# A change to a kernel

A Trainium2 kernel in raw Bass. Each change is traced through the code before it is run; then its result is given, and at the end why.

## The inputs

From the reference program:

~~~python
D_MODEL = 1024
BATCH = 1
SEQ = 512
DEPTH = 1
GDN_HEADS = 4
GDN_HEAD_DIM = 128
GDN_WIDTH = GDN_HEADS * GDN_HEAD_DIM
CONV_WIDTH = 4
CHUNK = 64
SWA_HEADS = 8
SWA_HEAD_DIM = 64
SWA_WIDTH = SWA_HEADS * SWA_HEAD_DIM
DILATED_PATTERNS = ((128, 1), (512, 4), (2048, 16))
NUM_BUCKETS = 32
MAX_DISTANCE = 2048
MIX_WIDTH = GDN_WIDTH + SWA_WIDTH
IN_SIZES = (GDN_WIDTH, GDN_WIDTH, GDN_WIDTH, GDN_WIDTH, GDN_HEADS, GDN_HEADS,
            SWA_WIDTH, SWA_WIDTH, SWA_WIDTH)
IN_COLS = sum(IN_SIZES)
D_FF = ((-(-8 * D_MODEL // 3)) + 255) // 256 * 256
RMS_EPS = 1e-6
DEPTH_2 = 2
GRID_W = 64
CTX_LEN = 256
HEAD_DIM = 64
Q_BLOCK = 128
ROPE_THETA = 10000.0
EPS = 1e-6
MIX_HALF = D_MODEL // 2
NA_HEADS = MIX_HALF // HEAD_DIM
NA_WIN_R = 8
NA_WIN_C = 16
DA_VDIM = 2 * HEAD_DIM
DA_HEADS = MIX_HALF // DA_VDIM
GQA_Q_HEADS = MIX_HALF // HEAD_DIM
GQA_KV_HEADS = GQA_Q_HEADS // 4
HY_WIDTH = MIX_HALF
HY_EMB_DIM = 33
HY_FILTER_ORDER = 64
HY_FAST_DECAY = 0.3
def setup_inputs(seed=0):
    out = dict(first_inputs(seed))
    for name, value in second_inputs(seed + 1).items():
        if name != "x":
            out[name + "_2"] = value
    return out
def setup_inputs(seed=0):
    import zlib
    import numpy as np
    out = dict(_drawn_inputs(seed))
    spreads = {}
    factors = {'ffn_conv_b_2': 7.279,
     'na_q_gain_2': 8.0,
     'na_k_gain_2': 8.0,
     'na_rpb_2': 64.0,
     'da_q_gain_2': 8.0,
     'da_k_gain_2': 8.0,
     'da_lambda_q1_2': 6.789,
     'da_lambda_k1_2': 5.757,
     'da_lambda_q2_2': 8.0,
     'da_lambda_k2_2': 8.0,
     'da_subln_gain_2': 4.798,
     'gqa_q_gain_2': 8.0,
     'gqa_k_gain_2': 8.0,
     'hy_conv_b_2': 4.462,
     'hy_b2_2': 2.732,
     'hy_freq_2': 8.0}
    for name, (base, spread) in spreads.items():
        noise = np.random.default_rng([zlib.crc32(name.encode()), seed]).standard_normal(out[name].shape)
        drawn = base * np.exp(spread * noise) if base else spread * noise
        out[name] = jnp.asarray(drawn.astype(out[name].dtype))
    for name, factor in factors.items():
        out[name] = (out[name] * factor).astype(out[name].dtype)
    return out
~~~

## The kernel

This version passes the check below. Parts that the changes do not touch are left out, as marked.

~~~python
import concourse.bass as bass
import numpy as np
from concourse import mybir
from concourse.alu_op_type import AluOpType as ALU
from contextlib import ExitStack
F32 = mybir.dt.float32
R32 = mybir.dt.float32r
ACT = mybir.ActivationFunctionType
AX = mybir.AxisListType
P = 128
D = 1024
DT = D // P
S = 512
CTX = 256
T = S + CTX
# ... lines 16 to 18 left out
HD = 64
CHUNK = 64
PAIRS = S // P
# ... lines 22 to 24 left out
GRID_W = 64
WIN_R, WIN_C = 8, 16
EMB, ORDER = 33, 64
BUCKETS = 32
MASKED = -1.0e30
# ... lines 30 to 36 left out
SLOTS = 4
SPLITS = 2
CHUNKS = ((0, 6), (6, 8), (14, 8))
FFN_UNITS = 2 * FT + DT * len(CHUNKS)
LINE = 640
# ... lines 42 to 79 left out
FIRST = {}
UNITS = 0
for _name, _n in STREAM:
    FIRST[_name] = UNITS
    UNITS += _n
ADA = 6 * DT
class Serial:
    def __init__(self, eng, own):
        self.eng, self.own, self.n, self.at, self.per = eng, own, 0, None, 0
    def enter(self, at, per):
        self.at, self.per, self.begin = at, per, self.n
# ... lines 91 to 93 left out
        self.at = None
def link(e, ins):
    e.n += 1
    ins.then_inc(e.own, 1)
    e.eng.wait_ge(e.own, e.n if e.at is None else e.at * e.per + (e.n - e.per))
class Core:
    def __init__(self, nc, ctx, dram):
        self.nc, self.ctx, self.dram = nc, ctx, dram
        self.at = nc.sbuf_base + (-nc.sbuf_base) % 32
# ... lines 103 to 108 left out
        self.mix = self.mix_flat.rearrange("p (t n) -> p t n", t=DT)
        self.mix_lo = self.over(mix_at, "mix_lo", DT * T, R32).rearrange("p (t n) -> p t n", t=DT)
        big_at = self.at
        self.big = self.place("big", 16384)
# ... lines 113 to 120 left out
        self.probs = self.place("probs", 2 * T).rearrange("p (s n) -> p s n", s=2)
        self.params = self.place("params", NPARAM)
        self.eps = self.par("eps")
        ada_at = self.at
# ... lines 125 to 127 left out
        levels_at = max(self.at, ada_at + 4 * (5 * D - CCOL["levels"][1]))
        self.at = levels_at + (-levels_at) % 32
# ... lines 130 to 135 stand in the diff
        self.small = self.place("small", 128)
        self.ps = ctx.enter_context(nc.psum_tensor("ps", [P, 8 * 512], F32))
        self.sems = {}
        self.slot_landed = [self.sem(f"slot_landed_{i}") for i in range(SLOTS)]
        self.unit_done = self.sem("unit_done")
# ... lines 141 to 151 left out
    def over(self, at, name, cols, dtype=F32):
        return self.nc.alloc_sbuf_tensor_at(name, [P, cols], dtype, offset=at)[:, :]
# ... lines 154 to 157 left out
    def sem(self, name):
        if name not in self.sems:
            self.sems[name] = self.ctx.enter_context(self.nc.semaphore(name))
        return self.sems[name]
    def bank(self, b, n=512, off=0):
        return self.ps[:, b * 512 + off:b * 512 + off + n]
# ... lines 164 to 173 left out
    def const(self, name, i=0, n=None):
        return self.consts[:, CCOL[name][0] + i:CCOL[name][0] + i + (n or P)]
# ... lines 176 to 178 left out
    def slot_ready(self, eng, u, loop=None):
        more = 0 if loop is None else loop[0] * (16 * loop[1] // SLOTS)
# ... lines 181 to 184 left out
def split_ahead(k, s, upto):
    upto = min(upto, UNITS)
    for u in range(k.u_next, upto):
        k.slot_ready(s.eng, u)
        if u >= SPLITS:
            s.eng.wait_ge(k.unit_done, u - SPLITS + 1)
        s.eng.copy(k.w_hi[:, u % SPLITS, :], k.ring[:, u % SLOTS, :]).then_inc(k.hi_done, 1)
    k.u_next = max(k.u_next, upto)
# ... lines 193 to 196 left out
def unit_products(k, pe, buf, slot, hi, lo, blocks, widths, ready=None):
# ... lines 198 to 207 left out
def dense_tensor(k, pe, name, tiles, hi, lo, widths, evac, ready=None, nbuf=4, behind=None):
# ... lines 209 to 217 left out
    per = D // width
# ... lines 219 to 234 left out
    for _ in range(times):
# ... lines 236 to 238 left out
    return sum(1 if other in GATHERED else DT for other in NORMS[:norms_before(name)])
def gathered_before(name):
    return (DT - 1) * GATHERED.index(name)
def norm_square(k, s, name, t, src, n, sq=None):
# ... lines 243 to 259 left out
        ins = s.eng.activation(k.small[:, 96:96 + n // P], k.bank(6, n // P), ACT.Sqrt, bias=k.eps)
    else:
        ins = s.eng.activation(k.rstd[:, 0:n], k.ps[:, 6 * 512:6 * 512 + n], ACT.Sqrt, bias=k.eps)
# ... lines 263 to 268 left out
    last = pe.matmul(k.bank(6), k.const("ones_d"), sq[:, t % 2, 0:S], start=t == 0, stop=t == DT - 1)
    if n > S:
        last = pe.matmul(k.bank(7, n - S), k.const("ones_d"), sq[:, t % 2, S:n], start=t == 0, stop=t == DT - 1)
# ... lines 272 to 278 left out
        last = pe.matmul(k.bank(6, 1, b), sq[:, 0, b * P:(b + 1) * P], k.const("ones_d")[:, 0:1], start=True, stop=True)
# ... lines 280 to 282 left out
        last = pe.matmul(k.ps[:, 2048 + b * P:2048 + (b + 1) * P], k.small[:, 104 + b:105 + b].broadcast_to([P, P]),
                         k.const("ident"), start=True, stop=True)
# ... lines 285 to 309 left out
    def lower(t):
        v.eng.wait_ge(k.sem("norm_hi"), c0 + t + 1)
        v.eng.tensor_tensor(lo[:, t, 0:n], bufs[t % 3], k.h_hi[:, t, 0:n].bitcast(F32), ALU.subtract)\
            .then_inc(k.sem("norm_lo"), 1)
        v.eng.wait_ge(k.sem("norm_lo"), c0 + t + 1)
# ... lines 315 to 332 left out
    def __init__(self, k, name, tiles, values, units, width, dst, before, rotated_before, jobs):
        self.k, self.name, self.tiles, self.values, self.units = k, name, tiles, values, units
        self.width, self.dst, self.b, self.r, self.jobs = width, dst, before, rotated_before, jobs
        self.evac = k.sem(name + "_evac")
        self.squares, self.summed = k.sem("head_squares"), k.sem("head_summed")
        self.rooted, self.normed = k.sem("head_rooted"), k.sem("head_normed")
        self.swapped, self.rotated = k.sem("head_swapped"), k.sem("head_rotated")
        n, slots = tiles, [[] for _ in range(max(tiles + units, len(jobs)) + 3)]
        rotates = jobs[0][5]
        for i in range(1, n):
            if rotates and i >= 2:
                slots[i].append(("turn", i - 2, 4))
            slots[i].append(("norm", i - 1, None))
        if rotates:
            slots[n] += [("turn", n - 2, 6)]
            slots[n + 1] += [("norm", n - 1, None)]
            slots[n + 2] += [("turn", n - 1, 6)]
        else:
            for j in range(n - 1, len(jobs)):
                slots[n + (j - n + 1) // 2].append(("norm", j, None))
        self.slots = slots
# ... lines 354 to 423 left out
    def vector(self, v):
        k, n = self.k, self.tiles
        for events in self.slots:
            for what, j, bank in events:
                x, _, gain, _, _, _ = self.jobs[j]
                size = x.shape[-1]
                if what == "norm":
                    v.eng.wait_ge(self.rooted, self.b + j + 1)
                    if j < n:
                        v.eng.wait_ge(self.evac, j + 1)
                    link(v, v.eng.reciprocal(k.rstd[:, 0:size], k.probs[:, j % 2, 0:size]))
                    v.eng.scalar_tensor_tensor(x, x, gain, k.rstd[:, 0:size], ALU.mult, ALU.mult).then_inc(self.normed, 1)
                    v.eng.wait_ge(self.normed, self.b + j + 1)
                else:
                    v.eng.wait_ge(self.swapped, self.r + j + 1)
                    link(v, v.eng.tensor_tensor(k.probs_t[:, 0:S], k.bank(bank), k.const("sin", 0, S), ALU.mult))
                    link(v, v.eng.tensor_tensor(x[:, 0:S], x[:, 0:S], k.const("cos", 0, S), ALU.mult))
                    v.eng.tensor_tensor(x[:, 0:S], x[:, 0:S], k.probs_t[:, 0:S], ALU.add).then_inc(self.rotated, 1)
                    v.eng.wait_ge(self.rotated, self.r + j + 1)
        v.eng.wait_ge(k.unit_done, FIRST[self.values] + self.units)
        for b in range(3):
            link(v, v.eng.tensor_copy(self.dst[:, b, :], k.bank(b, self.width)))
class Attention:
    def __init__(self, k, before, products_before, items):
        self.k, self.b, self.items = k, before, items
        self.scores, self.maxed, self.exps = k.sem("att_scores"), k.sem("att_maxed"), k.sem("att_exps")
        self.normed, self.turned, self.copied = k.sem("att_normed"), k.sem("att_turned"), k.sem("att_copied")
        self.summed, self.stored = k.sem("att_summed"), k.sem("att_stored")
        self.m, n = [], products_before
        for it in items:
            self.m.append(n)
            n += not it["open"]
    def tensor(self, pe, bias_loaded=None):
        k, N = self.k, len(self.items)
# ... lines 458 to 490 left out
    def vector(self, v, between=None):
        k, N = self.k, len(self.items)
        for i in range(N + 3):
# ... lines 494 to 501 left out
            if 1 <= i <= N:
# ... lines 503 to 508 left out
                    link(v, v.eng.tensor_tensor(k.small[:, 8 + j:9 + j], k.small[:, 8 + j:9 + j], it["factor"], ALU.mult))
                if it["adds"]:
                    ins = v.eng.scalar_tensor_tensor(pr, pr, k.small[:, 8 + j:9 + j], k.turns[(i - 2) % 3][:, 0:n],
                                                     ALU.mult, ALU.add)
                else:
                    ins = v.eng.tensor_scalar(pr, pr, k.small[:, 8 + j:9 + j], None, ALU.mult)
                ins.then_inc(self.normed, 1)
                v.eng.wait_ge(self.normed, self.b + i)
            if i >= 3 and not self.items[i - 3]["open"]:
                it, m = self.items[i - 3], self.m[i - 3]
                v.eng.wait_ge(self.summed, m + 1)
                v.eng.tensor_copy(it["out"], k.bank(6 + m % 2, P)[it["rows"]]).then_inc(self.stored, 1)
                v.eng.wait_ge(self.stored, m + 1)
    def scalar(self, s):
        k, N = self.k, len(self.items)
        for i in range(N + 2):
            if i >= 2 and not self.items[i - 2]["open"]:
                n = P * len(self.items[i - 2]["values"])
                m = self.m[i - 2]
                s.eng.wait_ge(self.turned, m + 1)
                if m >= self.m[0] + 1:
                    s.eng.wait_ge(self.summed, m)
                s.eng.copy(k.probs_t[:, 0:n], k.ps[:, 2048:2048 + n]).then_inc(self.copied, 1)
            if i < N:
                n = P * len(self.items[i]["values"])
                s.eng.wait_ge(self.maxed, self.b + i + 1)
                if i >= 3:
                    if self.items[i - 3]["open"]:
                        s.eng.wait_ge(self.normed, self.b + i - 1)
                    else:
                        s.eng.wait_ge(self.turned, self.m[i - 3] + 1)
# ... lines 540 to 545 stand in the diff
    def lower(t):
        v.eng.wait_ge(k.sem("norm_hi"), c0 + t + 1)
        v.eng.tensor_tensor(lo[:, t, 0:S], k.sq[:, t % 2, 0:S], k.h_hi[:, t, 0:S].bitcast(F32),
                            ALU.subtract).then_inc(k.sem("norm_lo"), 1)
        v.eng.wait_ge(k.sem("norm_lo"), c0 + t + 1)
# ... lines 551 to 557 left out
def plain_norm_scalar(k, s, name):
    norm_root(k, s, name, S)
    c0 = DT * LOWERED.index(name)
    for t in range(DT):
        s.eng.wait_ge(k.sem("norm_scaled"), c0 + t + 1)
        s.eng.copy(k.h_hi[:, t, 0:S], k.sq[:, t % 2, 0:S]).then_inc(k.sem("norm_hi"), 1)
MIXES = ["mix1", "mix_e", "mix_o"]
def mix_split_scalar(k, s, name, n):
    for t in range(DT):
        s.eng.copy(k.h_hi[:, t, 0:n], k.mix[:, t, 0:n]).then_inc(k.sem("mix_hi"), 1)
def mix_split_vector(k, v, name, n):
    c0 = DT * MIXES.index(name)
    for t in range(DT):
        v.eng.wait_ge(k.sem("mix_hi"), c0 + t + 1)
        v.eng.tensor_tensor(k.mix_lo[:, t, 0:n], k.mix[:, t, 0:n], k.h_hi[:, t, 0:n].bitcast(F32), ALU.subtract)\
            .then_inc(k.sem("mix_lower"), 1)
def post_norm_vector(k, v, name, m, gain):
    rstd = norm_rstd(k, v, name, S)
    for t in range(DT):
# ... lines 577 to 590 stand in the diff
        v.eng.wait_ge(k.unit_done, FIRST[name] + j + 1)
        for q, (a, b) in enumerate(parts):
            base = 1024 * (j % 3)
            ins = v.eng.scalar_tensor_tensor(k.x[:, j, a:b], k.ps[:, base + a:base + b], k.mod[:, layer, 16 + j, q:q + 1],
                                             k.x[:, j, a:b], ALU.mult, ALU.add)
            if q == len(parts) - 1:
                ins.then_inc(evac, 1)
                v.eng.wait_ge(evac, j + 1)
# ... lines 599 to 603 left out
class Ffn:
    def __init__(self, k, name, layer, n, ada, norm, total=None):
        self.k, self.name, self.layer, self.n, self.total = k, name, layer, n, total
        self.parts = ((0, S), (S, n)) if n > S else ((0, S),)
        self.u0, self.ada, self.norm = FIRST[name], ada, norm
        self.lin, self.act, self.taps = k.sem(name + "_lin"), k.sem(name + "_act"), k.sem(name + "_taps")
        self.hidden, self.upper, self.ready = k.sem(name + "_hidden"), k.sem(name + "_upper"), k.sem(name + "_ready")
        self.added = k.sem(name + "_added")
        if layer is not None:
            self.w, self.b = COL[f"ffn_w{layer}"][0], COL[f"ffn_b{layer}"][0]
# ... lines 614 to 617 left out
    def ada_load(self, s, n, it=0):
        if self.ada is None or n >= ADA:
            return
        k, at = self.k, ADA * self.ada + n
# ... lines 622 to 633 left out
    def ada_tile(self, v, n, it=0):
        if self.ada is None:
            return
        k, at = self.k, ADA * self.ada + n
# ... lines 638 to 652 left out
        for scale in (8, 32):
# ... lines 654 to 725 left out
def ffn_vector(f, v):
    k, n = f.k, f.n
    for c, (m0, nm) in enumerate(CHUNKS):
# ... lines 729 to 756 left out
        per = (2 * (2 * len(f.parts) - 1) if f.layer is not None else 0) + (2 if f.ada is not None else 0)
# ... lines 758 to 766 left out
        for j in range(DT):
            buf = 1024 * (j % 3)
            v.eng.wait_ge(k.unit_done, u + 2 * nm + j + 1)
            if f.layer is None:
                if c == 0:
                    ins = v.eng.tensor_copy(f.total[:, j, :], k.bank(2 * (j % 3)))
                else:
                    ins = v.eng.tensor_tensor(f.total[:, j, :], k.bank(2 * (j % 3)), f.total[:, j, :], ALU.add)
            else:
                for q, (a, b) in enumerate(f.parts):
                    ins = v.eng.scalar_tensor_tensor(k.x[:, j, a:b], k.ps[:, buf + a:buf + b],
# ... lines 778 to 805 left out
def attn_views(k):
    return (k.view(k.big, 0, 4, T), k.view(k.big, 4 * T, 4, T), k.view(k.big, 8 * T, 6, HALF))
def dil_views(k):
    return (k.view(k.big, 0, 4, S), k.view(k.big, 2048, 4, S), k.view(k.big, 4096, 4, HALF),
# ... lines 810 to 826 stand in the diff
    bias = k.view(k.big, 12 * T, 8, 14 * GRID_W)
    out = []
    for i in (4, 5, 0, 1, 2, 3):
        for h in range(8):
            r, t = slice(HD * (h % 2), HD * (h % 2) + HD), h // 2
            vals = [val[:, b, t * P:(t + 1) * P] for b in range(6)]
            blk = slice(i * P, (i + 1) * P)
            if i < 4:
                out.append(item(q[r, t, blk], [(key[r, t, 0:S], 0), (key[r, t, S:T], S)],
                                [(k.const("flip"), bias[:, h, (6 - 2 * i) * GRID_W:(6 - 2 * i) * GRID_W + S], 0)],
                                vals, k.mix[r, t, blk], rows=r))
            else:
                out.append(item(q[r, t, blk], [(key[r, t, S:T], 0)], [], vals[4:], k.mix[r, t, blk], rows=r))
    return out
def na_mask_vector(k, v, i):
    if 6 <= i < 14:
        if i == 6:
            v.eng.wait_ge(k.sem("na_bias"), 256)
# ... lines 845 to 876 stand in the diff
                      [(q[:, t, :], k.const("heads64"), k.par("na_q"), "eps_query", float(HD), False) for t in range(4)]
                      + [(key[:, t, :], k.const("heads64"), k.par("na_k"), "eps", 1.0, False) for t in range(4)]
                      + [(k.mix[:, 4 + t, :], k.const("heads128"), k.par("subln"), "eps_subln", SUBLN, False)
                         for t in range(4)])
def diff_project(k):
    q, key, val = attn_views(k)
    return Projection(k, "w_diff_qk", 8, "w_diff_v", 4, HALF, val, 8, 0,
                      [(q[:, t, :], k.const("heads64"), k.par("da_q"), "eps_query", float(HD), True) for t in range(4)]
                      + [(key[:, t, :], k.const("heads64"), k.par("da_k"), "eps", 1.0, True) for t in range(4)])
def gqa_project(k):
    q, key, val = gqa_views(k)
# ... lines 888 to 928 left out
def start_scalar(k, s):
    s.eng.wait_ge(k.loaded, 32)
    s.eng.wait_ge(k.sem("lam_sums"), 1)
    s.eng.activation(k.small[:, 114:116], k.bank(7, 2), ACT.Exp).then_inc(k.sem("lam_exps"), 1)
    s.eng.wait_ge(k.sem("lam_exps"), 1)
def values_vector(k, v, name, units, dst, width, blocks):
    v.eng.wait_ge(k.unit_done, FIRST[name] + units)
    for b in range(blocks):
        link(v, v.eng.tensor_copy(dst[:, b, :], k.bank(b, width)))
def dil_project_tensor(k, pe):
    dense_tensor(k, pe, "w_dil_qk", 8, k.h_hi, k.lo1, (S,), k.sem("dil_project_evac"), (k.sem("norm_lo"), 0))
    pe.wait_ge(k.sem("dil_project_evac"), 8)
    pe.wait_ge(k.sem("dil_tables"), 48)
    hot, rel, logs = k.big[0:BUCKETS, 10240:10240 + LINE], k.big[0:BUCKETS, 10880:10888], k.big[0:1, 10888:10888 + LINE]
    for off, n, b in ((0, 512, 6), (512, LINE - 512, 7)):
        pe.matmul(k.ps[0:8, b * 512:b * 512 + n], rel, hot[:, off:off + n], start=True, stop=False)
        last = pe.matmul(k.ps[0:8, b * 512:b * 512 + n], k.consts[0:1, CCOL["ones"][0]:CCOL["ones"][0] + 8],
                         logs[:, off:off + n], start=False, stop=True)
    last.then_inc(k.sem("dil_lines"), 1)
    for u in range(4):
# ... lines 949 to 961 stand in the diff
    s.eng.wait_ge(k.sem("dil_lines_out"), 16)
    s.eng.dma_start(dil_views(k)[3], bass.AP(k.dram["lines"], 0, [[1, P], [LINE, 8], [1, S]])).then_inc(k.sem("dil_bias"), 16)
def gdn_project_tensor(k, pe):
    slot = FIRST["w_gdn_gates"] % SPLITS
    pe.wait_ge(k.lo_done, FIRST["w_gdn_gates"] + 1)
    for b in range(DT):
        w = slice(b * GATES, (b + 1) * GATES)
        last = products(pe, k.ps[0:GATES, 512:2 * 512], (k.w_hi[:, slot, w], k.w_lo[:, slot, w]),
                        (k.h_hi[:, b, 0:S], k.lo1[:, b, 0:S]), b == 0, b == DT - 1)
    last.then_inc(k.unit_done, 1)
# ... lines 972 to 980 left out
def gdn_project_scalar(k, s):
# ... lines 982 to 991 left out
    def root(j):
# ... lines 993 to 995 left out
        s.eng.activation(k.probs[:, j % 2, 0:S], k.bank(5 + 2 * (j % 2)), ACT.Sqrt, bias=k.par("eps_delta" if j < 4 else "eps"),
                         scale=float(P) if j < 4 else 1.0).then_inc(k.sem("head_rooted"), 1)
    for j in range(16):
# ... lines 999 to 1001 left out
        src = k.bank(2 * (j % 4))
# ... lines 1003 to 1034 left out
    beta, _, soft = gate_rows(k)
# ... lines 1036 to 1041 left out
        link(s, s.eng.activation(soft, soft, ACT.Exp, scale=-1.0))
        s.eng.activation(soft, soft, ACT.Ln, bias=k.par("one")[DECAYS]).then_inc(k.sem("gates_exp"), 1)
# ... lines 1044 to 1071 left out
    beta, y, _ = gate_rows(k)
    if j == 3:
        pe.wait_ge(k.sem("gates_rows"), 1)
        for row, at, bank in ((y, DECAYS, 1), (beta, slice(0, GH), 3)):
# ... lines 1076 to 1086 left out
        for bank, tile, left in ((0, 8 + h, "masks_v_left"), (1, 4 + h, "masks_k_left")):
# ... lines 1088 to 1095 left out
        base = 2 + 3 * (h % 2)
# ... lines 1097 to 1107 left out
        blk = slice(4 * h, 4 * h + 4)
        v.eng.wait_ge(k.sem("masks_exp"), 3 * h + 3)
        link(v, v.eng.tensor_tensor(m["a"][:, blk, :], m["a"][:, blk, :], mats(k.const("later")), ALU.mult))
        link(v, v.eng.tensor_tensor(m["at"][:, blk, :], m["at"][:, blk, :], mats(k.const("upto")), ALU.mult))
    for h in range(GH):
        blk = slice(4 * h, 4 * h + 4)
# ... lines 1114 to 1126 left out
        blk = slice(4 * h, 4 * h + 4)
# ... lines 1128 to 1130 left out
        base = 2 + 3 * (h % 2)
        for dst, b in ((m["a"][:, blk, :], base), (m["at"][:, blk, :], base + 1),
                       (m["egc"][:, h, :].rearrange("p (b n) -> p b n", b=4), base + 2)):
# ... lines 1134 to 1153 left out
        blk = slice(4 * h, 4 * h + 4)
# ... lines 1155 to 1162 left out
    link(v, v.eng.tensor_tensor(dst, all_blocks(k.const("ident")), dst, ALU.subtract))
# ... lines 1164 to 1219 left out
        blk = slice(4 * h, 4 * h + 4)
# ... lines 1221 to 1429 left out
        for n, (table, src) in enumerate((("cos", "z"), ("sin", "z"), ("cos", "even"), ("sin", "odd"))):
# ... lines 1431 to 1457 left out
    for n, (src, table) in enumerate((("yc", "inverse_cos"), ("ys", "inverse_sin"))):
# ... lines 1459 to 1473 left out
def sync_program(k, sp):
    d = k.dram
    for half, landed in enumerate(k.x_loaded):
        tiles = slice(half * DT // 2, (half + 1) * DT // 2)
# ... lines 1478 to 1481 left out
    for name, n in STREAM:
        u0 = FIRST[name]
        def load(a, it=0):
            if u0 + a >= SLOTS:
                sp.wait_ge(k.lo_done, it * SLOTS + (u0 + a - SLOTS + 1))
            sp.dma_start(k.ring[:, (u0 + a) % SLOTS, :], d[name][it * SLOTS + a]).then_inc(k.slot_landed[(u0 + a) % SLOTS], 16)
# ... lines 1488 to 1492 left out
        for a in range(looped * SLOTS, n):
            load(a)
            if u0 + a == SLOTS - 1:
                for dst, src in ((k.consts[:, 0:early], d["consts"][:, 0:early]),
                                 (k.consts[:, late:NCONST], d["consts"][:, late:NCONST]), (k.x[:, :, S:T], d["ctx"])):
                    sp.dma_start(dst, src).then_inc(k.loaded_late, 16)
# ... lines 1499 to 1501 left out
def gpsimd_program(k, pool):
    def lower(a, it=0):
# ... lines 1504 to 1514 stand in the diff
    act.dma_start(k.big[0:BUCKETS, 10880:10888], d["rel_bias"]).then_inc(hot, 16)
    act.dma_start(k.big[0:1, 10888:10888 + LINE], d["log_counts"]).then_inc(hot, 16)
def load_na_bias(k, act):
    bias = k.view(k.big, 12 * T, 8 * 14, GRID_W)
    wide = 2 * GRID_W - 1
# ... lines 1520 to 1524 left out
def load_hyena_net(k, act):
    b, d = hy_views(k), k.dram
    for name, src in (("w1", "hy_w1"), ("w2", "hy_w2"), ("w3", "hy_w3"), ("feats", "feats")):
        act.dma_start(b[name], d[src]).then_inc(k.sem("hy_net_loaded"), 16)
def load_hyena_tables(k, act):
    b, d = hy_views(k), k.dram
    for name, src, landed in (("w4", "hy_w4", "hy_tables"), ("decay", "decay", "hy_tables"),
                              ("cos", "dft_cos", "hy_transforms"), ("sin", "dft_sin", "hy_transforms")):
        act.dma_start(b[name], d[src]).then_inc(k.sem(landed), 16)
def tensor_program(k, pe):
    start_tensor(k, pe)
    k.after(pe, "start")
# ... lines 1537 to 1544 stand in the diff
    k.after(pe, "gdn_project")
    gdn_masks_tensor(k, pe)
# ... lines 1547 to 1562 left out
    ffn_tensor(ffn1(k), pe, norm_lo("norm2"))
# ... lines 1564 to 1581 stand in the diff
    hy_turn_tensor(k, pe)
    k.after(pe, "hy_turn")
# ... lines 1584 to 1592 left out
def scalar_program(k, act):
    s = Serial(act, k.sem("scalar_own"))
    end = lambda stage: stage_end(k, act, k.scalar_stages, stage)
# ... lines 1596 to 1602 left out
    split_ahead(k, s, SPLITS)
    end("start")
    plain_norm_scalar(k, s, "norm1")
# ... lines 1606 to 1612 stand in the diff
    end("gdn_project")
    gdn_masks_scalar(k, s)
# ... lines 1615 to 1638 left out
    end("ffn1_post")
    modulate_scalar(k, s, "mod_a0", 0, 0, T)
# ... lines 1641 to 1652 stand in the diff
    along_scalar(k, s, "w_out_e", k.sem("mix_e_evac"), "mod_f0", k.x, T)
    end("mix_e_out")
# ... lines 1655 to 1658 left out
    modulate_scalar(k, s, "mod_a1", 1, 0, T)
    end("mod_a1")
# ... lines 1661 to 1667 stand in the diff
    load_hyena_tables(k, act)
    hy_turn_scalar(k, s)
# ... lines 1670 to 1684 left out
def vector_program(k, dve):
    v = Serial(dve, k.sem("vector_own"))
    end = lambda stage: stage_end(k, dve, k.vector_stages, stage)
# ... lines 1688 to 1694 left out
    plain_norm_vector(k, v, "norm1", "g_mix_pre", k.lo1)
# ... lines 1696 to 1702 stand in the diff
    end("gdn_project")
# ... lines 1704 to 1728 left out
    modulate_vector(k, v, "mod_a0", k.lo2, T)
# ... lines 1730 to 1740 stand in the diff
    residual_vector(k, v, "w_out_e", 0, T, k.sem("mix_e_evac"), "mod_f0")
# ... lines 1742 to 1746 left out
    modulate_vector(k, v, "mod_a1", k.lo2, T)
# ... lines 1748 to 1754 stand in the diff
    end("hy_turn")
# ... lines 1756 to 1768 left out
    end("ffn3")
# ... lines 1770 to 1775 stand in the diff
            sync_program(k, sp)
        @block.gpsimd
        def _(pool):
            gpsimd_program(k, pool)
        @block.tensor
        def _(pe):
            tensor_program(k, pe)
        @block.scalar
        def _(act):
            scalar_program(k, act)
        @block.vector
        def _(dve):
            vector_program(k, dve)
def constants():
# ... lines 1790 to 1792 left out
    same = i // CHUNK == j // CHUNK
# ... lines 1794 to 1807 left out
    first = np.clip(cq - WIN_C // 2, 0, GRID_W - WIN_C)
    out["na_mask"][:] = np.where((ck >= first) & (ck < first + WIN_C), 0, MASKED)
    t = np.arange(S)
    pairs = HD // 4
# ... lines 1812 to 1837 left out
    tiles = lambda a: np.ascontiguousarray(a.reshape(4, P, -1).transpose(1, 0, 2).astype(f))
# ... lines 1839 to 1841 left out
def by_output(w, blocks=DT):
# ... lines 1843 to 1847 left out
    per = 1024 // n
# ... lines 1849 to 1853 left out
    first, out = alternate(gate, up), []
    for m0, nm in CHUNKS:
        out.append(first[2 * m0:2 * (m0 + nm)])
        rows = np.zeros((DT, P, D), np.float32)
# ... lines 1858 to 1862 left out
def padded(a, first=0):
# ... lines 1864 to 1904 left out
    both = lambda v: np.repeat(cols(v), 2, axis=1)
# ... lines 1906 to 1931 left out
def kernel(**inputs):
# ... lines 1933 to 1940 left out
    dram["lines"] = nc.dram_tensor("bias_lines", (8, LINE), F32)
    dram["out"] = nc.dram_tensor("out_0", (P, DT, S), F32, kind="ExternalOutput").ap()
# ... lines 1943 to 1946 left out
~~~

## The check

Each version is built for the chip and then run in the instruction-level simulator with its race detector on. The run must end, and the outputs must be finite and agree with the reference within bounds. A version can fail by a data race, a semaphore race, a deadlock, NaN or inf, wrong values, a read of memory that it has not written, or a refusal by the build. The simulator fills memory that was never written with NaN and refuses most reads of bytes that still belong to an earlier tile.

## Change 1, to the kernel above

~~~diff
--- before.py
+++ after.py
@@ -130,6 +130,8 @@
         self.turns = [self.probs[:, 0, :], self.probs[:, 1, :],
                       self.over(levels_at - 4 * T, "probs_third", T)]
         self.ada = self.over(ada_at, "ada_place", 5 * D).rearrange("p (s n) -> p s n", s=5)
+        self.pair_probs = [self.probs.rearrange("p s n -> p (s n)"), self.over(ada_at, "pair_probs", 2 * T)]
+        self.pair_turned = self.over(ada_at + 4 * 2 * T, "pair_turned", 4 * T)
         self.consts = self.place("consts", NCONST)
         self.mod_flat = self.place("mod", 2 * 96)
         self.mod = self.mod_flat.rearrange("p (l n s) -> p l n s", l=2, s=2)
@@ -540,6 +542,164 @@
                 s.eng.activation(k.turns[i % 3][:, 0:n], k.ps[:, 1024 * (i % 2):1024 * (i % 2) + n], ACT.Exp,
                                  bias=k.small[:, i % 4:i % 4 + 1],
                                  accum_out=k.small[:, 4 + i % 4:5 + i % 4]).then_inc(self.exps, 1)
+class PairAttention:
+    def __init__(self, k, pairs, width, before=None):
+        self.k, self.pairs, self.width = k, pairs, width
+        self.scores, self.maxed, self.exps = k.sem("pair_scores"), k.sem("pair_maxed"), k.sem("pair_exps")
+        self.inverted, self.scaled, self.mixed = k.sem("pair_inverted"), k.sem("pair_scaled"), k.sem("pair_mixed")
+        self.turned, self.summed, self.stored = k.sem("pair_turned"), k.sem("pair_summed"), k.sem("pair_stored")
+        self.copied = (k.sem("pair_copied_a"), k.sem("pair_copied_b"))
+        self.first = before.last if before is not None else dict(pairs=0, scaled=0, mixed=0, chunks=0, copies=(0, 0))
+        self.joined = [sum(it["joined"] for it in pairs[:p]) for p in range(len(pairs))]
+        chunks, copies = self.first["chunks"], list(self.first["copies"])
+        self.chunks, self.use, self.freed, N = {}, {}, [], len(pairs)
+        for p in range(1, N + 2):
+            for h in range(2):
+                if h == 1 and p >= 2:
+                    self.use[(p - 2, 2)] = len(self.freed)
+                    self.freed.append((self.stored, self.nth(p - 1)))
+                if p <= N and (h == 0 or not pairs[p - 1]["joined"]):
+                    self.use[(p - 1, h)], self.chunks[(p - 1, h)] = len(self.freed), []
+                    for b in range(0, pairs[p - 1]["blocks"], 3):
+                        chunks, copies[h] = chunks + 1, copies[h] + 1
+                        self.chunks[(p - 1, h)].append((len(self.freed), b, min(b + 3, pairs[p - 1]["blocks"]), chunks, copies[h]))
+                        self.freed.append((self.copied[h], copies[h]))
+        joined = sum(it["joined"] for it in pairs)
+        self.last = dict(pairs=self.nth(N), mixed=self.first["mixed"] + joined, chunks=chunks, copies=tuple(copies),
+                         scaled=self.first["scaled"] + 2 * N - joined)
+    def nth(self, p):
+        return self.first["pairs"] + p
+    def score_at(self, p, h):
+        base = 1536 * (p % 2)
+        return base if h == 0 else base + (768 if self.pairs[p]["keys"].shape[-1] > 512 else 512)
+    def probs(self, p, h):
+        return self.k.pair_probs[p % 2][:, h * self.width:h * self.width + self.pairs[p]["keys"].shape[-1]]
+    def probs_turned(self, p, h, a, b):
+        at = (2 * (p % 2) + h) * self.width
+        return self.k.pair_turned[:, at + a * P:at + b * P]
+    def small(self, p, first, h):
+        at = first + 2 * (p % 2) + h
+        return self.k.small[:, at:at + 1]
+    def turn_bank(self, use):
+        return 6 + use % 2
+    def reuse(self, pe, use):
+        if use >= 2:
+            pe.wait_ge(*self.freed[use - 2])
+    def score(self, pe, p):
+        k, it = self.k, self.pairs[p]
+        n = it["keys"].shape[-1]
+        if p >= 2:
+            if self.pairs[p - 2]["bias"] is None:
+                pe.wait_ge(self.exps, 2 * self.nth(p - 1))
+            else:
+                pe.wait_ge(self.maxed, 2 * self.nth(p - 1))
+        pieces = [(0, 0, n), (1, 0, n)] if n <= 512 else [(0, 0, 512), (1, 0, n - 512), (1, n - 512, n), (0, 512, n)]
+        for h, a, b in pieces:
+            r, at = slice(HD * h, HD * h + HD), self.score_at(p, h)
+            last = pe.matmul(k.ps[:, at + a:at + b], it["q"][r], it["keys"][r, a:b], start=True, stop=True)
+        last.then_inc(self.scores, 1)
+    def turn(self, pe, p, h):
+        k, it = self.k, self.pairs[p]
+        if it["joined"]:
+            pe.wait_ge(self.mixed, self.first["mixed"] + self.joined[p] + 1)
+        else:
+            pe.wait_ge(self.scaled, self.first["scaled"] + 2 * p - self.joined[p] + h + 1)
+        for use, a, b, _, _ in self.chunks[(p, h)]:
+            self.reuse(pe, use)
+            src = self.probs(p, 1 if it["joined"] else h)
+            for i in range(a, b):
+                last = pe.transpose(k.bank(self.turn_bank(use), P, (i - a) * P), src[:, i * P:(i + 1) * P], k.const("ident"))
+            last.then_inc(self.turned, 1)
+    def sum(self, pe, p):
+        k, it, use = self.k, self.pairs[p], self.use[(p, 2)]
+        for h in range(1 if it["joined"] else 2):
+            pe.wait_ge(self.copied[h], self.chunks[(p, h)][-1][4])
+        self.reuse(pe, use)
+        out, n = self.turn_bank(use) * 512, it["blocks"]
+        for b, val in enumerate(it["values"]):
+            if it["joined"]:
+                last = pe.matmul(k.ps[:, out:out + P], val, self.probs_turned(p, 0, b, b + 1), start=b == 0, stop=b == n - 1)
+            else:
+                for h in range(2):
+                    r = slice(HD * h, HD * h + HD)
+                    last = pe.matmul(k.ps[r, out:out + P], val[:, r], self.probs_turned(p, h, b, b + 1), start=b == 0,
+                                     stop=b == n - 1)
+        last.then_inc(self.summed, 1)
+    def tensor(self, pe):
+        N = len(self.pairs)
+        for p in range(N + 2):
+            if p < N:
+                self.score(pe, p)
+            if 1 <= p <= N:
+                self.turn(pe, p - 1, 0)
+            if p >= 2:
+                self.sum(pe, p - 2)
+            if 1 <= p <= N and not self.pairs[p - 1]["joined"]:
+                self.turn(pe, p - 1, 1)
+    def scalar(self, s):
+        k, N = self.k, len(self.pairs)
+        for p in range(N + 1):
+            if p >= 1:
+                for use, a, b, turned, _ in self.chunks[(p - 1, 0)]:
+                    s.eng.wait_ge(self.turned, turned)
+                    s.eng.copy(self.probs_turned(p - 1, 0, a, b), k.bank(self.turn_bank(use), (b - a) * P))\
+                        .then_inc(self.copied[0], 1)
+            if p < N:
+                it, n = self.pairs[p], self.pairs[p]["keys"].shape[-1]
+                for h in range(2):
+                    s.eng.wait_ge(self.maxed, 2 * self.nth(p) + (2 if it["bias"] is None else h + 1))
+                    at = self.score_at(p, h)
+                    src, sign = (k.ps[:, at:at + n], 1.0) if it["bias"] is None else (self.probs(p, h), -1.0)
+                    s.eng.activation(self.probs(p, h), src, ACT.Exp, bias=self.small(p, 0, h), scale=sign,
+                                     accum_out=self.small(p, 4, h)).then_inc(self.exps, 1)
+    def vector(self, v):
+        k, N = self.k, len(self.pairs)
+        def invert(p, h):
+            it = self.pairs[p]
+            v.eng.wait_ge(self.exps, 2 * self.nth(p) + h + 1)
+            if it["joined"] and h == 1:
+                link(v, v.eng.reciprocal(self.small(p, 8, h), self.small(p, 4, h)))
+                ins = v.eng.tensor_tensor(self.small(p, 8, h), self.small(p, 8, h), it["factor"], ALU.mult)
+            else:
+                ins = v.eng.reciprocal(self.small(p, 8, h), self.small(p, 4, h))
+            ins.then_inc(self.inverted, 1)
+        for p in range(N + 2):
+            if p < N:
+                it, n = self.pairs[p], self.pairs[p]["keys"].shape[-1]
+                v.eng.wait_ge(self.scores, self.nth(p) + 1)
+                for h in range(2):
+                    at = self.score_at(p, h)
+                    if it["bias"] is None:
+                        ins = v.eng.tensor_reduce(self.small(p, 0, h), k.ps[:, at:at + n], AX.X, ALU.max, negate=True)
+                    else:
+                        ins = v.eng.tensor_tensor_reduce(self.probs(p, h), k.ps[:, at:at + n], it["bias"][h], 1.0, -MASKED,
+                                                         ALU.add, ALU.min, self.small(p, 0, h))
+                    ins.then_inc(self.maxed, 1)
+            if p >= 2:
+                v.eng.wait_ge(self.summed, self.nth(p - 2) + 1)
+                v.eng.tensor_copy(self.pairs[p - 2]["out"], k.bank(self.turn_bank(self.use[(p - 2, 2)]), P))\
+                    .then_inc(self.stored, 1)
+            if p < N:
+                invert(p, 0)
+            if 1 <= p <= N and not self.pairs[p - 1]["joined"]:
+                for use, a, b, turned, _ in self.chunks[(p - 1, 1)]:
+                    v.eng.wait_ge(self.turned, turned)
+                    v.eng.tensor_copy(self.probs_turned(p - 1, 1, a, b), k.bank(self.turn_bank(use), (b - a) * P))\
+                        .then_inc(self.copied[1], 1)
+            if p < N:
+                invert(p, 1)
+                if self.pairs[p]["joined"]:
+                    v.eng.wait_ge(self.inverted, 2 * self.nth(p) + 2)
+                    v.eng.wait_ge(self.scaled, self.first["scaled"] + 2 * p - self.joined[p] + 1)
+                    v.eng.scalar_tensor_tensor(self.probs(p, 1), self.probs(p, 1), self.small(p, 8, 1), self.probs(p, 0),
+                                               ALU.mult, ALU.add).then_inc(self.mixed, 1)
+        v.eng.wait_ge(self.stored, self.nth(N))
+    def gpsimd(self, pool):
+        for p, it in enumerate(self.pairs):
+            for h in range(1 if it["joined"] else 2):
+                pool.wait_ge(self.inverted, 2 * self.nth(p) + h + 1)
+                pool.tensor_scalar(self.probs(p, h), self.probs(p, h), self.small(p, 8, h), 1.0, ALU.mult, ALU.mult)\
+                    .then_inc(self.scaled, 1)
 def plain_norm_vector(k, v, name, gain, lo):
     rstd = norm_rstd(k, v, name, S)
     c0 = DT * LOWERED.index(name)
@@ -577,14 +737,6 @@
         link(v, v.eng.scalar_tensor_tensor(m[:, t, 0:S], m[:, t, 0:S], k.par(gain, t), rstd,
                                           ALU.mult, ALU.mult))
         v.eng.tensor_tensor(k.x[:, t, 0:S], k.x[:, t, 0:S], m[:, t, 0:S], ALU.add).then_inc(k.sem("x_updated"), 1)
-def copy_out_scalar(k, s, name, tiles, dst, width, evac, scale=None):
-    for j in range(tiles):
-        s.eng.wait_ge(k.unit_done, FIRST[name] + j + 1)
-        split_ahead(k, s, FIRST[name] + j + 1 + SPLITS)
-        w = width(j)
-        src = k.ps[:, 1024 * (j % 4):1024 * (j % 4) + w]
-        s.eng.activation(dst(j), src, ACT.Copy, scale=1.0 if scale is None else scale(j)).then_inc(evac, 1)
-        s.eng.wait_ge(evac, j + 1)
 def residual_vector(k, v, name, layer, n, evac, norm):
     parts = ((0, S), (S, n)) if n > S else ((0, S),)
     for j in range(DT):
@@ -810,17 +962,18 @@
             k.view(k.big, 6144, 8, S))
 def item(q, keys, bias, values, out, rows=slice(0, P), factor=None, adds=False, is_open=False):
     return dict(q=q, keys=keys, bias=bias, values=values, out=out, rows=rows, factor=factor, adds=adds, open=is_open)
-def dil_items(k):
+def pair(q, keys, values, out, bias=None, factor=None):
+    return dict(q=q, keys=keys, values=values, blocks=len(values), out=out, bias=bias, factor=factor,
+                joined=factor is not None)
+def dil_pairs(k):
     q, key, val, bias = dil_views(k)
     out = []
-    for h in range(8):
-        r, t = slice(HD * (h % 2), HD * (h % 2) + HD), h // 2
+    for t in range(4):
         for i in range(4):
             n = (i + 1) * P
             blk = slice(i * P, n)
-            out.append(item(q[r, t, blk], [(key[r, t, 0:n], 0)],
-                            [(k.const("flip"), bias[:, h, S - n:S], 0)],
-                            [val[:, b, t * P:(t + 1) * P] for b in range(i + 1)], k.mix[r, 4 + t, blk], rows=r))
+            out.append(pair(q[:, t, blk], key[:, t, 0:n], [val[:, b, t * P:(t + 1) * P] for b in range(i + 1)],
+                            k.mix[:, 4 + t, blk][:, ::-1], bias=[bias[:, 2 * t + h, S - n:S] for h in range(2)]))
     return out
 def na_items(k):
     q, key, val = attn_views(k)
@@ -845,32 +998,26 @@
         bias = k.view(k.big, 12 * T + (i - 6) * 14 * GRID_W, 14, GRID_W)
         v.eng.tensor_tensor(bias, bias, k.const("na_mask", 0, GRID_W).unsqueeze(1).broadcast_to([P, 14, GRID_W]),
                             ALU.add).then_inc(k.sem("na_masked"), 1)
-def diff_items(k):
+def diff_pairs(k):
     q, key, val = attn_views(k)
     out = []
     for t in range(4):
         vals = [val[:, b, t * P:(t + 1) * P] for b in range(6)]
         for i in range(6):
             blk = slice(i * P, (i + 1) * P)
-            for sub in range(2):
-                r = slice(HD * sub, HD * sub + HD)
-                keys = [(key[r, t, 0:S], 0), (key[r, t, S:T], S)] if i < 4 else [(key[r, t, S:T], 0)]
-                out.append(item(q[r, t, blk], keys, [], vals if i < 4 else vals[4:], k.mix[:, 4 + t, blk],
-                                factor=k.small[:, 116:117] if sub else None, adds=sub == 1, is_open=sub == 0))
+            out.append(pair(q[:, t, blk], key[:, t, 0:T] if i < 4 else key[:, t, S:T], vals if i < 4 else vals[4:],
+                            k.mix[:, 4 + t, blk], factor=k.small[:, 116:117]))
     return out
 def gqa_views(k):
     return k.view(k.big, 0, 4, T), k.view(k.big, 4 * T, 1, T), k.view(k.big, 5 * T, 6, P)
-def gqa_items(k):
+def gqa_pairs(k):
     q, key, val = gqa_views(k)
-    out = []
-    for t in range(4):
-        for e in range(2):
-            r = slice(HD * e, HD * e + HD)
-            for i in range(4):
-                blk = slice(i * P, (i + 1) * P)
-                out.append(item(q[r, t, blk], [(key[r, 0, 0:S], 0), (key[r, 0, S:T], S)], [],
-                                [val[:, b, :] for b in range(6)], k.mix[r, t, blk], rows=r))
-    return out
+    return [pair(q[:, t, i * P:(i + 1) * P], key[:, 0, 0:T], [val[:, b, :] for b in range(6)],
+                 k.mix[:, t, i * P:(i + 1) * P]) for t in range(4) for i in range(4)]
+def pair_stages(k):
+    dil = PairAttention(k, dil_pairs(k), S)
+    diff = PairAttention(k, diff_pairs(k), T, dil)
+    return dict(dil=dil, diff=diff, gqa=PairAttention(k, gqa_pairs(k), T, diff))
 def na_project(k):
     q, key, val = attn_views(k)
     return Projection(k, "w_na_qk", 8, "w_na_v", 4, HALF, val, 16, 8,
@@ -949,13 +1096,23 @@
         values_unit(k, pe, "w_dil_v", k.lo1, 4, HALF, u)
 def dil_project_vector(k, v):
     v.eng.wait_ge(k.sem("dil_lines"), 1)
-    v.eng.tensor_copy(k.big[0:8, 11528:11528 + LINE], k.ps[0:8, 6 * 512:6 * 512 + LINE]).then_inc(k.sem("dil_lines_kept"), 1)
+    v.eng.tensor_scalar(k.big[0:8, 11528:11528 + LINE], k.ps[0:8, 6 * 512:6 * 512 + LINE], -1.0, None, ALU.mult)\
+        .then_inc(k.sem("dil_lines_kept"), 1)
     v.eng.wait_ge(k.sem("dil_lines_kept"), 1)
     values_vector(k, v, "w_dil_v", 4, dil_views(k)[2], HALF, 4)
 def dil_project_scalar(k, s):
     q, key, _, _ = dil_views(k)
-    copy_out_scalar(k, s, "w_dil_qk", 8, lambda j: (q if j < 4 else key)[:, j % 4, :], lambda j: S,
-                    k.sem("dil_project_evac"), lambda j: HD ** -0.5 if j < 4 else 1.0)
+    evac = k.sem("dil_project_evac")
+    for j in range(8):
+        s.eng.wait_ge(k.unit_done, FIRST["w_dil_qk"] + j + 1)
+        split_ahead(k, s, FIRST["w_dil_qk"] + j + 1 + SPLITS)
+        src = k.bank(2 * (j % 4))
+        if j < 4:
+            s.eng.activation(q[:, j, :].rearrange("p (b n) -> p b n", b=4)[:, :, ::-1], src.rearrange("p (b n) -> p b n", b=4),
+                             ACT.Copy, scale=-HD ** -0.5).then_inc(evac, 1)
+        else:
+            s.eng.copy(key[:, j - 4, :], src).then_inc(evac, 1)
+        s.eng.wait_ge(evac, j + 1)
     s.eng.wait_ge(k.sem("dil_lines_kept"), 1)
     s.eng.dma_start(k.dram["lines"].ap(), k.big[0:8, 11528:11528 + LINE]).then_inc(k.sem("dil_lines_out"), 16)
     split_ahead(k, s, FIRST["w_dil_v"] + 4 + SPLITS)
@@ -1504,11 +1661,21 @@
         pool.wait_ge(k.hi_done, it * SLOTS + (a + 1))
         pool.tensor_tensor(k.w_lo[:, a % SPLITS, :], k.ring[:, a % SLOTS, :], k.w_hi[:, a % SPLITS, :].bitcast(F32),
                            ALU.subtract).then_inc(k.lo_done, 1)
-    with pool.Fori(0, UNITS // SLOTS) as it:
-        for a in range(SLOTS):
-            lower(a, it)
-    for a in range(UNITS // SLOTS * SLOTS, UNITS):
-        lower(a)
+    def lower_units(first, end):
+        loops = (end - first) // SLOTS
+        if loops >= 2:
+            with pool.Fori(0, loops) as it:
+                for a in range(SLOTS):
+                    lower(first + a, it)
+            first += loops * SLOTS
+        for a in range(first, end):
+            lower(a)
+    done = 0
+    for stage, values, units in (("dil", "w_dil_v", 4), ("diff", "w_diff_v", 4), ("gqa", "w_gqa_v", 1)):
+        lower_units(done, FIRST[values] + units + SPLITS)
+        done = FIRST[values] + units + SPLITS
+        k.pairs[stage].gpsimd(pool)
+    lower_units(done, UNITS)
 def load_distance_tables(k, act):
     hot, d = k.sem("dil_tables"), k.dram
     act.dma_start(k.big[0:BUCKETS, 10240:10240 + LINE], d["buckets"]).then_inc(hot, 16)
@@ -1537,8 +1704,7 @@
     norm_gathered_sum(k, pe, "norm1", S)
     dil_project_tensor(k, pe)
     k.after(pe, "dil_project")
-    pe.wait_ge(k.sem("dil_bias"), 16)
-    Attention(k, 0, 0, dil_items(k)).tensor(pe)
+    k.pairs["dil"].tensor(pe)
     k.after(pe, "dil_attend")
     pe.wait_ge(k.loaded_late, 48)
     gdn_project_tensor(k, pe)
@@ -1564,18 +1730,18 @@
     norm_tensor(k, pe, "mod_a0", T)
     diff_project(k).tensor(pe, k.lo2, norm_lo("mod_a0"))
     k.after(pe, "diff_project")
-    Attention(k, 32, 32, diff_items(k)).tensor(pe)
+    k.pairs["diff"].tensor(pe)
     k.after(pe, "diff_attend")
     na_project(k).tensor(pe, k.lo2)
     k.after(pe, "na_project")
-    Attention(k, 80, 56, na_items(k)).tensor(pe, (k.sem("na_masked"), 8))
+    Attention(k, 0, 0, na_items(k)).tensor(pe, (k.sem("na_masked"), 8))
     k.after(pe, "na_attend")
     dense_tensor(k, pe, "w_out_e", DT, k.h_hi, k.mix_lo, (S, CTX), k.sem("mix_e_evac"), mix_lower("mix_e"), nbuf=3)
     norm_gathered_sum(k, pe, "mod_f0", T)
     ffn_tensor(Ffn(k, "w_ffn2", 0, T, 1, "mod_a1"), pe, norm_lo("mod_f0"))
     gqa_project(k).tensor(pe, k.lo2, norm_lo("mod_a1"))
     k.after(pe, "gqa_project")
-    Attention(k, 128, 104, gqa_items(k)).tensor(pe)
+    k.pairs["gqa"].tensor(pe)
     k.after(pe, "gqa_attend")
     dense_tensor(k, pe, "w_hy", 12, k.h_hi, k.lo2, (S,), k.sem("hy_taps_done"), behind=lambda j: hy_net_tensor(k, pe, j))
     k.after(pe, "hy_project")
@@ -1606,7 +1772,7 @@
     end("norm1")
     dil_project_scalar(k, s)
     end("dil_project")
-    Attention(k, 0, 0, dil_items(k)).scalar(s)
+    k.pairs["dil"].scalar(s)
     end("dil_attend")
     act.wait_ge(k.loaded_late, 48)
     gdn_project_scalar(k, s)
@@ -1641,12 +1807,12 @@
     end("mod_a0")
     diff_project(k).scalar(s)
     end("diff_project")
-    Attention(k, 32, 32, diff_items(k)).scalar(s)
+    k.pairs["diff"].scalar(s)
     end("diff_attend")
     na_project(k).scalar(s)
     end("na_project")
     load_na_bias(k, act)
-    Attention(k, 80, 56, na_items(k)).scalar(s)
+    Attention(k, 0, 0, na_items(k)).scalar(s)
     end("na_attend")
     mix_split_scalar(k, s, "mix_e", T)
     end("mix_e_split")
@@ -1661,7 +1827,7 @@
     gqa_project(k).scalar(s)
     end("gqa_project")
     load_hyena_net(k, act)
-    Attention(k, 128, 104, gqa_items(k)).scalar(s)
+    k.pairs["gqa"].scalar(s)
     end("gqa_attend")
     hy_project_scalar(k, s)
     end("hy_project")
@@ -1696,7 +1862,8 @@
     end("norm1")
     dil_project_vector(k, v)
     end("dil_project")
-    Attention(k, 0, 0, dil_items(k)).vector(v)
+    dve.wait_ge(k.sem("dil_bias"), 16)
+    k.pairs["dil"].vector(v)
     end("dil_attend")
     dve.wait_ge(k.loaded_late, 48)
     gdn_project_vector(k, v)
@@ -1730,11 +1897,11 @@
     end("mod_a0")
     diff_project(k).vector(v)
     end("diff_project")
-    Attention(k, 32, 32, diff_items(k)).vector(v)
+    k.pairs["diff"].vector(v)
     end("diff_attend")
     na_project(k).vector(v)
     end("na_project")
-    Attention(k, 80, 56, na_items(k)).vector(v, lambda i: na_mask_vector(k, v, i))
+    Attention(k, 0, 0, na_items(k)).vector(v, lambda i: na_mask_vector(k, v, i))
     end("na_attend")
     mix_split_vector(k, v, "mix_e", T)
     end("mix_e_split")
@@ -1748,7 +1915,7 @@
     end("mod_a1")
     gqa_project(k).vector(v)
     end("gqa_project")
-    Attention(k, 128, 104, gqa_items(k)).vector(v)
+    k.pairs["gqa"].vector(v)
     end("gqa_attend")
     hy_project_vector(k, v)
     end("hy_project")
@@ -1770,6 +1937,7 @@
 def build(nc, dram):
     with ExitStack() as ctx:
         k = Core(nc, ctx, dram)
+        k.pairs = pair_stages(k)
         block = ctx.enter_context(nc.Block())
         @block.sync
         def _(sp):
~~~

### Trace

1. Hunks in order.
- Core: `pair_probs` = [`probs` flat, 1536 columns over `ada_at`]; `pair_turned`, 3072 columns at `ada_at + 6144` bytes.
- `PairAttention`: new `pair_*` semaphores; scores in PSUM columns 0..3071, turns and sums in banks 6 and 7; `small` columns 0..11; a GpSimd stage.
- `copy_out_scalar` removed.
- `dil_pairs`, `diff_pairs`, `gqa_pairs`, `pair_stages`: two heads per item; dil output written through `[:, ::-1]`.
- `dil_project_vector` negates the bias lines; `dil_project_scalar` writes q reversed per block, scale `-HD ** -0.5`.
- `gpsimd_program`: `lower_units` split around the three stages.
- Programs: pair stages called; na offsets become 0, 0; the `dil_bias` wait moves from TensorE to VectorE.
- `build`: `k.pairs`.

2. Overlay space. From `ada_at`, `pair_probs[1]` takes bytes 0..6143 and `pair_turned` 6144..18431. `ada_place` spans 20480 bytes, and `levels_at = max(self.at, ada_at + 4 * (5 * D - CCOL["levels"][1]))` suggests that of the constants only the levels table, loaded late, overlaps it. Lines 125 to 127 and the width of levels are left out, so an overlap with live constants cannot be computed. `probs_third` is used only by na, another stage.

3. Schedule tables for dil (N=16, pair p has p%4+1 blocks, none joined).
- p=1: use0 = turn(0,0), use1 = turn(0,1).
- p=2: use2 = turn(1,0), use3 = sum(0), use4 = turn(1,1).
- p=3: use5, use6 = sum(1), use7.
- p=4: use8 and use9 are chunks (0,3), (3,4) of turn(3,0); use10 = sum(2); use11 and use12.
The order in `tensor` is turn h0, sum, turn h1, which matches. `reuse` waits on `freed[use - 2]`, the reader of the same bank `6 + use % 2`. For sum(0), `freed` holds `(stored, nth(1))`, and VectorE's first store gives 1. Banks 6 and 7 alternate under those waits.

4. Deadlock? At p=2 TensorE issues score(2), which needs `maxed` 4, given in VectorE trip 1. turn(1,0) needs `scaled` 3, which needs `inverted` 3, given in trip 1 by `invert(1, 0)`. sum(0) needs `copied_b` 1, from trip 1, after `turned` 2. At p=4, use11 waits for `copied_a` of use9 (ScalarE trip 4). use12 waits for `stored` of pair 2, which VectorE trip 4 issues before its h1 copies. GpSimd lowers to `FIRST + units + SPLITS`, the count that `split_ahead(k, s, FIRST["w_dil_v"] + 4 + SPLITS)` supplies. No cycle in the printed lines.

5. Score banks, dil. n ≤ 512: parity 0 uses 0 and 512 (banks 0, 1), parity 1 uses 1536 and 2048 (banks 3, 4). The two heads are row tiles at partitions 0 and 64; the Trainium skill, "PSUM — Partial Sum Buffer", says different row tiles must not write one bank at once, and here the banks differ. Context pairs of diff (n=256) have the same layout.

6. Score banks, n=768, parity 0. `pieces` = (0,0,512), (1,0,256), (1,256,768), (0,512,768). Columns: h0 0..511 (bank 0); h1 768..1023 (bank 1); h1 1024..1535 (bank 2); h0 512..767 (bank 1). Each piece fits one bank. Bank 1, all 128 output partitions, is written by row tile 64 (second matmul) and by row tile 0 (fourth matmul). Is anything between them? Only the third matmul, (1,256,768); the sole increment is `last.then_inc(self.scores, 1)`, and no TensorE wait lies inside the loop. The same page says matmuls start and complete in program order, but that two row tiles writing one bank need synchronisation by software, since tiles run concurrently. The third matmul shares the row group of the second, so in practice it delays the fourth, which was evidently the purpose of the order. It is not a semaphore. Parity 1 repeats this in bank 4 (2304..2559 and 2048..2303). This is an unguarded cross-row-tile pair in one bank, first met at diff pair 0.

7. Readers of bank 1. VectorE reduces h0 (banks 0, 1) and h1 (banks 1, 2). ScalarE waits for `2 * nth(p) + 2` when bias is None, so both reductions are done before Exp. score(p) waits for `exps` ≥ `2 * nth(p - 1)`, both Exps of pair p-2. Closed.

8. `probs(p, h)` reuse in dil: VectorE's `tensor_tensor_reduce` at trip p overwrites what turn(p-2, h) read. VectorE waits `scores` nth(p)+1; score(p) follows turn(p-2, 0) and turn(p-2, 1) on TensorE, both issued in trip p-1, and matmuls complete in order. GpSimd's scaling of p-2 precedes those turns through `scaled`. For diff and gqa, ScalarE's Exp waits on `maxed`, which follows `scores`. The chain holds.

9. `small`. Column 0 group: rewritten at p+2 after VectorE waited `exps` in `invert(p, ·)`. Column 4 group: Exp p+2 waits on `maxed`, later on VectorE than the reciprocal of p. Column 8 group: `invert(p+2, h)` follows `scores` of p+2, hence the turns of p, hence `scaled` or `mixed`. Joined h=1: `link`, then the wait `inverted` ≥ 2·nth+2 guards the same-engine read. `scaled` counts: diff starts at 32, pair p gives 32+2p-p+1 = 33+p; gqa starts at 56. They agree.

10. `pair_turned` reuse. ScalarE's copy for pair p waits `turned` of turn(p,0), issued in trip p+1; sum(p-2), the reader of that parity, is in trip p. For h1 likewise. Ordered through TensorE.

11. Semaphore ownership. `maxed`, `inverted`, `stored`, `mixed`, `copied_b` come from VectorE; `exps`, `copied_a` from ScalarE; `scaled` from GpSimd; the rest from TensorE. One incrementing engine each. na now starts the `att_*` counts at 0 and is their only user.

12. sum, unjoined. `k.ps[r, out:out + P]` for h=0 and h=1 are quadrants 0-1 and 2-3 of one bank, both with `start=b == 0`. The skill's PSUM page makes groups in different quadrants independent. Correct accumulation.

13. dil values. PSUM holds −s with queries reversed; bias lines are negated, and the lost `flip` matmul is replaced by the reversal. With scale 1.0 and initial +1e30, the reduce writes −(s+b) and its minimum −max. Exp of `-1.0 * src + bias` gives exp(s+b−max). The reversed store restores query order. `dve.wait_ge(k.sem("dil_bias"), 16)` guards the new reader. The signature of `tensor_tensor_reduce` and the builder's handling of negative steps are not printed; a refusal is possible but not shown. GpSimd operands are all SBUF.

14. Stage start: use0 and use1 have no `reuse` wait; `k.after(pe, "dil_project")` covers banks 6 and 7. GpSimd's first access follows `inverted`.

15. Weighing. Counts, values and buffer reuse close on printed waits. The riskiest new access is the pair of writes to bank 1 from two row tiles in step 6. It carries no semaphore; the line that closes it in practice is the `pieces` order, with (1, n-512, n) between the two, together with in-order matmul completion. Lesser risks are the unseen ada overlay and the legality of the new reduce. A pass is the single likeliest outcome, with a PSUM conflict the next.

Verdict before the run: it passes the check (chance of passing: 57 in 100).

### Result

The version failed with a data race.

~~~text
PsumBankConflict: PSUM bank conflict (core 0): PE WRITE(ps) and the earlier PE WRITE(ps) both use PSUM bank 1, partitions 0-31, and nothing orders them: the earlier instruction is PE instruction #3865 and engine PE is only synchronized with PE instructions through #3863. PSUM collision: two Tensor Engine matmuls from different row tiles (stationary operands at SBUF partitions 64 and 0, tiling mode 64x128) write the same PSUM bank quadrant (partitions 0-127 and 0-127) without ordering. The PE array runs different row tiles of one tiling mode concurrently; on trn2 this is NRT error 1004 (PSUM_COLLISION) at 4 or more fp32 columns per matmul and silently wrong sums at 1-2 columns.
Prior Instruction I-4783 :  PE Matmult out=[dt.float32@ps_set+768:[[4096, 128], [1, 256]]] in=[dt.float32@big_54_set+1051648:[[16384, 64], [1, 256]], dt.float32@big_54_set+1048576:[[16384, 64], [1, 128]]] start_tensor_calc=True stop_tensor_calc=True tile_size=(64, 128) tile_position=(64, 0) 
Current Instruction I-4785 :  PE Matmult out=[dt.float32@ps_set+512:[[4096, 128], [1, 256]]] in=[dt.float32@big_54_set+3584:[[16384, 64], [1, 256]], dt.float32@big_54_set:[[16384, 64], [1, 128]]] start_tensor_calc=True stop_tensor_calc=True tile_size=(64, 128) tile_position=(0, 0)  update:S[pair_scores]++1
~~~

## Trying a fix

Step 6 found this fault. I-4783 is its second piece, `ps`+768 from partition 64; I-4785 is its fourth, `ps`+512 from partition 0, incrementing `pair_scores`. PE is synchronized only through #3863, before #3865. A completion wait must separate them, in bank 4 too.

~~~diff
--- before.py
+++ after.py
@@ -550,4 +550,5 @@
         self.turned, self.summed, self.stored = k.sem("pair_turned"), k.sem("pair_summed"), k.sem("pair_stored")
         self.copied = (k.sem("pair_copied_a"), k.sem("pair_copied_b"))
+        self.begun = k.sem("pair_begun")
         self.first = before.last if before is not None else dict(pairs=0, scaled=0, mixed=0, chunks=0, copies=(0, 0))
         self.joined = [sum(it["joined"] for it in pairs[:p]) for p in range(len(pairs))]
@@ -594,8 +595,12 @@
             else:
                 pe.wait_ge(self.maxed, 2 * self.nth(p - 1))
-        pieces = [(0, 0, n), (1, 0, n)] if n <= 512 else [(0, 0, 512), (1, 0, n - 512), (1, n - 512, n), (0, 512, n)]
-        for h, a, b in pieces:
+        pieces = [(0, 0, n), (1, 0, n)] if n <= 512 else [(1, 0, n - 512), (0, 0, 512), (1, n - 512, n), (0, 512, n)]
+        for i, (h, a, b) in enumerate(pieces):
+            if i == 3:
+                pe.wait_ge(self.begun, self.nth(p) + 1)
             r, at = slice(HD * h, HD * h + HD), self.score_at(p, h)
             last = pe.matmul(k.ps[:, at + a:at + b], it["q"][r], it["keys"][r, a:b], start=True, stop=True)
+            if i == 0:
+                last.then_inc(self.begun, 1)
         last.then_inc(self.scores, 1)
     def turn(self, pe, p, h):
~~~

The partition-64 write to the shared bank now comes first and increments `pair_begun`; the partition-0 write waits for it. Every pair increments once, so `nth(p) + 1` holds from dil through diff and gqa, and later increments follow the wait. The middle pieces use the outer banks. One more semaphore is needed. The larger risk is a fault in the joined pairs or in the overlay over `ada_at`, which the stopped run hid; a pass is more likely than not. Chance of passing: 76 in 100.

The patched version passed the check.

The pass confirms that a completion wait between the two writes satisfies the detector; the patched version was not run on a chip. The patch cures the fault: `pair_begun` is incremented by the earlier matmul at completion, and bank 4 of odd pairs goes through the same line. It gives up the overlap of the last piece with the first. The increments of pairs with n of at most 512 only keep the count uniform.

## Why change 1 failed

By the Trainium skill, "PSUM — Partial Sum Buffer", different row tiles must not use one bank at once, and software must synchronise them. Only queue order stood between these writes, and ending in order does not stop an overlap.

On a chip an overlap at 256 columns raises error 1004 by that page; whether the 512-column matmul that stood between them always prevents it is not run.

The trace in hindsight. Step 6 found the exact pair and called it "an unguarded cross-row-tile pair in one bank". Step 15 then closed it: "the line that closes it in practice is the `pieces` order". That rested on step 6's "so in practice it delays the fourth", but a third matmul issued between the two does not make the fourth wait for the second to complete, and step 6 had itself noted "It is not a semaphore". The Trainium skill, "TensorE: Matmul & The Clock Gate", shows matmuls of different row groups starting about 4 ns apart and overlapping while still ending in order. With no `wait_ge` in the printed loop, the forecast had to be a failure by a data race in PSUM.

Step 4 has a further slip, which does not change its conclusion. It says that score(2) needs `maxed` 4, given in VectorE trip 1, but `2 * self.nth(p - 1)` is 2 at p = 2 in dil, and VectorE gives it in trip 0. The counts of step 9 (32, 33+p, 56) recount correctly, and the order of turns and scores in step 8 holds. The pass of the patched version fits the rest of the forecast: no second fault showed behind the first.

To carry over. When a change packs matmul outputs from operands at different start partitions (row tiles) into PSUM, compute the bank of every piece; where two row tiles of one tiling mode write one bank and quadrant, the second write must be ordered after the completion of the first, for instance by a semaphore that the first matmul or a later one increments and a TensorE wait on it before the second write. Another matmul placed between them does not count as that wait.
